# A change to a kernel

A Trainium2 kernel in raw Bass. Each change is traced through the code before it is run; then its result is given, and at the end why.

## The inputs

From the reference program:

~~~python
D_MODEL = 1024
BATCH = 1
SEQ = 256
DEPTH = 2
N_CONV_LAYERS = DEPTH // 2
N_ATTN_LAYERS = DEPTH - N_CONV_LAYERS
N_HEADS = 8
HEAD_DIM = D_MODEL // (2 * N_HEADS)
V_HEAD_DIM = 2 * HEAD_DIM
CONV_WIDTH = 31
FFN_CONV_WIDTH = 3
D_FF = ((8 * D_MODEL // 3 + 255) // 256) * 256
N_BUCKETS = 32
MAX_DISTANCE = 128
MAX_EXACT = N_BUCKETS // 2
Q_BLOCK = 128
EPS = 1e-6
N_MIXERS = 2
CHUNK = 64
RMS_EPS = 1e-6
RWKV_HEAD = 64
RWKV_HEADS = D_MODEL // RWKV_HEAD
DECAY_LORA = max(32, int(round(1.8 * D_MODEL ** 0.5 / 32)) * 32)
A_LORA = max(32, int(round(1.8 * D_MODEL ** 0.5 / 32)) * 32)
GATE_LORA = max(32, int(round(0.6 * D_MODEL ** 0.8 / 32)) * 32)
GN_EPS = 64e-5
N_SHIFT_MIX = 6
SGU_BLOCK = 128
D_SGU = D_MODEL
SGU_GROUPS = 8
SGU_GROUP_DIM = D_SGU // SGU_GROUPS
LN_EPS = 1e-5
D_FF_2 = -(-8 * D_MODEL // (3 * 256)) * 256
N_A = (DEPTH + 1) // N_MIXERS + (0 if N_MIXERS == 2 else 0)
N_B = DEPTH // N_MIXERS
_drawn_inputs = setup_inputs
def setup_inputs(seed=0):
    out = dict(first_inputs(seed))
    for name, value in second_inputs(seed + 1).items():
        if name != "x":
            out[name + "_2"] = value
    return out
def setup_inputs(seed=0):
    import zlib
    import numpy as np
    out = dict(_drawn_inputs(seed))
    spreads = {}
    factors = {'cm_b1': 2.966, 'rwkv_gn_b_2': 3.584, 'sgu_b_in_2': 4.847, 'sgu_ln_b_2': 8.0}
    for name, (base, spread) in spreads.items():
        noise = np.random.default_rng([zlib.crc32(name.encode()), seed]).standard_normal(out[name].shape)
        drawn = base * np.exp(spread * noise) if base else spread * noise
        out[name] = __import__('jax').numpy.asarray(drawn.astype(out[name].dtype))
    for name, factor in factors.items():
        out[name] = (out[name] * factor).astype(out[name].dtype)
    return out
~~~

## The kernel

This version passes the check below. Parts that the changes do not touch are left out, as marked.

~~~python
from contextlib import ExitStack
import math
import numpy as np
import concourse.bass as bass
from concourse import mybir
F32 = mybir.dt.float32
F32R = mybir.dt.float32r
ALU = mybir.AluOpType
ACT = mybir.ActivationFunctionType
AX_X = mybir.AxisListType.X
ds = bass.ds
P = 128
D = 1024
T = 256
DC = D // P
# ... lines 16 to 20 left out
HEADS = 8
# ... lines 22 to 27 left out
RH = 16
RN = 64
# ... lines 30 to 93 left out
CONSTS = [("ident", P), ("ones", P), ("eps", 3), ("heads", P), ("before", P), ("upto", P),
# ... lines 95 to 102 left out
def constants():
    s, t = np.arange(P)[:, None], np.arange(P)[None, :]
    out = np.zeros((P, NCONST), np.float32)
    def put(name, value):
        out[:value.shape[0], CCOL[name]:CCOL[name] + value.shape[1]] = value
    put("ident", np.eye(P))
    put("ones", np.ones((P, P)))
    put("heads", (s // RN == t // RN) * 1.0)
# ... lines 111 to 117 left out
    put("half_row", (np.arange(30)[None, :] == 14 + s // RN) * 1.0)
# ... lines 119 to 121 left out
def program(nc, w8, w11, wmod, par, con, xin, relb, crow, lora_in, lora_out, sgu_ws, sgu_bs, out):
    scratch = nc.dram_tensor("rel_bias_rows", (HEADS, 384), F32, kind="Internal").ap()
    with ExitStack() as ctx:
        used = {}
        def S(name):
            if name not in used:
                used[name] = ctx.enter_context(nc.semaphore(name))
            return used[name]
        base = nc.sbuf_base + (-nc.sbuf_base) % 32
        top = [base]
        def fixed(name, shape, dt=F32):
            n = 4 * int(np.prod(shape[1:]))
            t = nc.alloc_sbuf_tensor_at(name, shape, dt, offset=top[0])
# ... lines 135 to 146 left out
        root = fixed("root", [P, 2, T])
        inv = fixed("inv", [P, 2, T])
# ... lines 149 to 158 left out
        products = fixed("products", [P, 256])
# ... lines 160 to 162 left out
        def at(place, name, shape, dt=F32, plus=0):
            return nc.alloc_sbuf_tensor_at(name, shape, dt, offset=arena + (int(place * F) + plus) // 32 * 32)
# ... lines 165 to 172 left out
        modraw = at(5, "modraw", [P, SLOTS, D], plus=8 * FC * T)
        cond = at(13, "cond", [P, D])
        modlate, modlast = at(0, "modlate", [P, 2, D]), at(5, "modlast", [P, 2, D])
# ... lines 176 to 187 left out
        VT = at(10, "VT", [P, 2, D])
        bias = at(11, "bias", [P, HEADS, T])
        biasrev = at(12, "biasrev", [P, HEADS, T])
        pr = at(2, "pr", [P, 2, 2, T], plus=4096)
        aa = at(3, "aa", [P, 2, T])
        aT = at(3, "aT", [P, 2, T], plus=2048)
        O = at(4, "O", [P, HEADS, T])
        H = at(1, "H", [P, DC, T + 1])
        XX = at(0, "XX", [P, DC, T])
        RH2 = at(4, "RH2", [P, DC, T], F32R)
        RL2 = at(5, "RL2", [P, DC, T], F32R)
        xs = at(9, "xs", [P, DC, T]), at(7, "xs_a", [P, DC, T]), at(8, "xs_g", [P, DC, T])
        l1 = at(10, "l1", [P, DC, 2 * LORA + 2 * P])
        l2 = at(12, "l2", [P, 3, D])
        R_ = at(8, "R_", [P, DC, T])
        K_ = at(6, "K_", [P, DC, T])
        V_ = at(7, "V_", [P, DC, T])
        W_ = at(9, "W_", [P, DC, T])
        A_ = at(7, "A_", [P, DC, T])
        G_ = at(10, "G_", [P, DC, T])
        cum = at(0, "cum", [P, 2 * DC, P + 1])
        E1 = at(1, "E1", [P, 2 * DC, P + 1])
        E2 = cum
        KK = at(13, "KK", [P, DC, T])
        BON = at(6, "BON", [P, DC, T])
        AR = at(11, "AR", [P, DC, 2, 2, P])
        Bt_ = at(9, "Bt_", [P, DC, T])
        Kt_ = at(13, "Kt_", [P, DC, T])
# ... lines 216 to 222 stand in the diff
        TTd = nc.alloc_sbuf_tensor_at("TTd", [P, MAT, BLK], F32, offset=root_at)
        U = nc.alloc_sbuf_tensor_at("U", [P, BLK, BLK], F32, offset=xt_at)
        Tm = at(0, "Tm", [P, MAT, 2 * BLK])
        TT = at(2, "TT", [P, MAT, P])
        half = 2 * 4 * UW
        VR = nc.alloc_sbuf_tensor_at("VR", [P, 2, D], F32, offset=hi_at)
        Btok = nc.alloc_sbuf_tensor_at("Btok", [P, 2, D], F32, offset=lo_at)
        X32 = nc.alloc_sbuf_tensor_at("X32", [P, MAT, BLK], F32, offset=hi_at + half)
        X64 = (nc.alloc_sbuf_tensor_at("X64a", [P, RH, 2 * BLK], F32, offset=hi_at + half + 4096),
               at(1, "X64b", [P, RH, 2 * BLK], plus=4096))
        Zs = (nc.alloc_sbuf_tensor_at("Zs_a", [P, 2, 4, RN], F32, offset=hi_at + half + 8192),
              nc.alloc_sbuf_tensor_at("Zs_b", [P, 2, 4, RN], F32, offset=hi_at + half))
        Us = (nc.alloc_sbuf_tensor_at("Us_a", [P, 2, 4, RN], F32, offset=lo_at + half + 8192),
              nc.alloc_sbuf_tensor_at("Us_b", [P, 2, 4, RN], F32, offset=hi_at + half + 2048))
        apk = (nc.alloc_sbuf_tensor_at("apk_a", [P, 2, 4, 2 * P], F32, offset=lo_at + half),
               at(4, "apk_b", [P, 2, 4, 2 * P]))
        apb = (nc.alloc_sbuf_tensor_at("apb_a", [P, 2, 4, P], F32, offset=xt_at),
               at(5, "apb_b", [P, 2, 4, P]))
        G2 = at(13, "G2", [P, DC, T])
        SZ = nc.alloc_sbuf_tensor_at("SZ", [P, RH, RN], F32, offset=root_at)
        Us_ = at(5, "Us_", [P, DC, T])
        Vs_ = at(6, "Vs_", [P, DC, T])
        VNT = at(7, "VNT", [P, 2, DC, P])
        wsr = at(8, "wsr", [P, DC, P])
        wsT = at(8, "wsT", [P, DC, P], plus=4096)
        bsb = at(9, "bsb", [P, DC, P])
        ps01, ps23, ps45 = (ctx.enter_context(nc.psum_tensor(n, [P, 1024], F32)) for n in ("ps01", "ps23", "ps45"))
        PS = [x[:, 512 * n:512 * (n + 1)] for x in (ps01, ps23, ps45) for n in range(2)]
# ... lines 251 to 259 left out
        ident, ones, heads_ones = const("ident"), const("ones"), const("heads")
# ... lines 261 to 278 left out
        def rows_of(b):
            return slice(RN * (b % 2), RN * (b % 2 + 1))
# ... lines 281 to 320 left out
        def _(sp):
            sp.dma_start(cond[:], crow.to_broadcast([P, D])).then_inc(S("c_landed"), 16)
# ... lines 323 to 338 left out
            def distance_biases():
                sp.wait_ge(S("bias_rows"), 1)
                sp.dma_start(scratch, xt[0:HEADS].rearrange("p a t -> p (a t)")[:, 0:384]).then_inc(S("rows_stored"), 16)
                sp.wait_ge(S("rows_stored"), 16)
                sp.wait_ge(mod_done, LATE_MODS)
                skewed = bass.AP(tensor=scratch.tensor, offset=0, ap=[[1, P], [384, HEADS], [1, T]])
# ... lines 345 to 349 left out
            def gating_weights():
                sp.wait_ge(evac_done, START["sgu_v"])
                sp.dma_start(wsr[:], sgu_ws.rearrange("p (g j) -> p g j", g=DC)).then_inc(S("late_landed"), 16)
                sp.dma_start(bsb[:].rearrange("p g i -> p (g i)"), sgu_bs.to_broadcast([P, D])
# ... lines 354 to 394 left out
        def _(pe):
            def keep_busy(n, bank, width=T):
                for _ in range(n):
                    pe.matmul(PS[bank][:, 0:width], ones, con_sb[:, 0:width], start=True, stop=True)
# ... lines 399 to 410 left out
            def layer(name, oh, ol, between=None, peel_first=False, fresh=False, after_chunk=None, beside=0):
                kt, start = TILES[name], START[name]
                down = kt == KT_DOWN
                def body(i, last):
                    for r in range(SLOTS):
                        u = start + 4 * i + r
                        k0 = kt * (r % 2) if down else 0
                        bank = PS[r - r % 2 if down else r]
                        pe.wait_ge(lo_made, u + 1)
                        if not (fresh and isinstance(i, int) and i == 0):
                            wait(pe, evac_done, u - 3)
                        elif r == 0:
                            pe.wait_ge(evac_done, start)
                        for k in range(kt):
                            if r == 0 or (down and r == 1):
                                pe.wait_ge(S("hidden_split") if down else operand_ready, ready_at[name] + k0 + k + 1)
                            w = slice(k * P, (k + 1) * P)
                            first = k == 0 and (not down or r % 2 == 0)
                            final = k == kt - 1 and (not down or r % 2 == 1)
                            pe.matmul(bank[:, 0:T], lo[:, r, w], oh[:, k0 + k], start=first, stop=False)
                            pe.matmul(bank[:, 0:T], hi[:, r, w], ol[:, k0 + k], start=False, stop=False)
                            ins = pe.matmul(bank[:, 0:T], hi[:, r, w], oh[:, k0 + k], start=False, stop=final)
                            if after_chunk and isinstance(i, int) and i == 0 and r == 0:
                                after_chunk(k)
                            if beside and isinstance(i, int) and i == 0 and r == 0 and k < kt - 1:
                                keep_busy(1, 7, beside)
                        ins.then_inc(mm_done, 1)
                        if between:
                            between(i, r)
# ... lines 440 to 447 stand in the diff
            def norm(n):
                sum_chunks(S("xsq_ready"), DC * n, SQ, T, S("xstat_done"))
            def first_layer(name, n):
                def stat(k):
                    pe.wait_ge(S("xsq_ready"), DC * n + k + 1)
                    return pe.matmul(STAT[:, T:2 * T], ones, Y[:, k], start=(k == 0), stop=(k == DC - 1))
                def after_chunk(k):
                    if k >= 2:
                        stat(k - 2)
                def between(i, r):
                    if isinstance(i, int) and i == 0 and r == 0:
                        stat(DC - 2)
                        stat(DC - 1).then_inc(S("xstat_done"), 1)
                layer(name, OH, OL, between, peel_first=True, fresh=True, after_chunk=after_chunk)
            def out_layer(name, oh, ol, n, then):
                layer(name, oh, ol)
                pe.wait_ge(S("sq_added"), (DC - 2) * (n + 1))
                pe.matmul(STAT[:, 0:T], ones, SQ[:, 0], start=True, stop=False)
                pe.wait_ge(S("ysq_ready"), DC * (n + 1))
                pe.matmul(STAT[:, 0:T], ones, SQ[:, DC - 1], start=False, stop=True).then_inc(S("ystat_done"), 1)
                keep_busy(then, 7)
            pe.wait_ge(con_landed, 16)
            norm(0)
            pe.wait_ge(mod_done, 11)
            keep_busy(14, 7)
            layer("conv_up", OH, OL, between_conv_units)
            keep_busy(5, 6)
# ... lines 475 to 479 left out
            keep_busy(2, 0)
# ... lines 481 to 484 left out
            keep_busy(9, 0)
            out_layer("conv_down", OH, OL, 0, 0)
            pe.wait_ge(S("late_landed"), 32)
            pe.matmul(PS[6][0:HEADS, 0:384], small[0:32, 16:24], con_sb[0:32, CCOL["bucket"]:CCOL["bucket"] + 384],
                      start=True, stop=True).then_inc(S("rows_done"), 1)
            keep_busy(8, 7)
            norm(1)
            keep_busy(8, 7)
# ... lines 493 to 496 left out
            def transposes(count, src, banks, base):
                for g in range(count):
                    if g >= len(banks):
                        pe.wait_ge(S("turned_copied"), base + g - len(banks) + 1)
                    for q in range(4):
                        ins = pe.transpose(PS[banks[g % len(banks)]][:, q * P:(q + 1) * P], src(g, q), ident)
# ... lines 503 to 509 left out
            NA = 2 * HEADS
            def scores(n):
# ... lines 512 to 518 left out
                for c in range(2):
                    ins = pe.matmul(PS[2 * (n % 2) + c][:, 0:nk], ident, bias[:, h, T - nk:T], start=False, stop=True)
                ins.then_inc(S("att_scores"), 1)
            pe.wait_ge(S("att_scaled"), 1)
            scores(0)
            for n in range(NA + 2):
                if n + 1 < NA:
                    scores(n + 1)
                if 1 <= n <= NA:
                    m = n - 1
                    pe.wait_ge(S("att_probs"), m + 1)
                    if m == 1:
                        pe.wait_ge(S("lam_ready"), 1)
                    wait(pe, S("aT_copied"), m - 1)
                    for kb in range(m % 2 + 1):
                        ins = pe.transpose(PS[4 + m % 2][:, kb * P:(kb + 1) * P], aa[:, m % 2, kb * P:(kb + 1) * P], ident)
                    ins.then_inc(S("aT_done"), 1)
                if n >= 2:
                    m = n - 2
                    pe.wait_ge(S("aT_copied"), m + 1)
                    wait(pe, S("o_copied"), m - 1)
                    for kb in range(m % 2 + 1):
                        ins = pe.matmul(PS[6 + m % 2][:, 0:P], VT[:, kb, (m // 2) * P:(m // 2 + 1) * P],
                                        aT[:, m % 2, kb * P:(kb + 1) * P], start=(kb == 0), stop=(kb == m % 2))
                    ins.then_inc(S("pv_done"), 1)
            for c in range(HEADS):
                pe.wait_ge(S("osq_ready"), c + 1)
                w = CCOL["whole_row"] + 7 - c
                ins = pe.matmul(PS[0][0:HEADS, 0:T], con_sb[:, w:w + HEADS], SQ[:, c], start=(c == 0), stop=(c == HEADS - 1))
            ins.then_inc(S("ostat_done"), 1)
            keep_busy(4, 7)
# ... lines 550 to 556 stand in the diff
            keep_busy(8, 7)
            layer("ffn1_up", OH, OL, peel_first=True, beside=P)
            out_layer("ffn1_down", GH, GL, 3, 10)
            norm(4)
            keep_busy(20, 7)
            def half_sums(dst, src, c):
                w = CCOL["half_row"] + 14 - 2 * c
                return pe.matmul(dst, con_sb[:, w:w + RH], src, start=(c == 0), stop=(c == DC - 1))
            def spread_halves(dst, head_rows, rows, c):
                return pe.matmul(dst, head_rows[:, c * P:(c + 1) * P], rows, start=True, stop=True)
            def kk_sum(c):
                pe.wait_ge(S("kksq_ready"), c + 1)
                half_sums(PS[4][0:RH, 0:T], (root, inv)[c % 2][:, 0], c).then_inc(S("kk_summed"), 1)
            def kk_sums(i, r):
                if 4 * i + r:
                    kk_sum(4 * i + r - 1)
            layer("rw_k", OH, OL, kk_sums, peel_first=True, beside=P)
            pe.wait_ge(S("late_landed"), 64)
            pe.wait_ge(evac_done, START["rw_k"] + 6)
            for k in range(DC):
                for j in range(2):
                    pe.wait_ge(S("xs_ready"), DC * j + k + 1)
                    ins = pe.matmul(PS[j][LORA * j:LORA * (j + 1), 0:T], l1[:, k, LORA * j:LORA * (j + 1)], xs[j][:, k],
                                    start=(k == 0), stop=(k == DC - 1))
                    if k == DC - 1:
                        ins.then_inc(S("lora1_done"), 1)
# ... lines 583 to 590 left out
            for j in range(3 * DC):
                bank = PS[5 + j % 3]
                wait(pe, S("lora2_used"), j - 2)
                if j < 2 * DC:
# ... lines 595 to 597 left out
                    ins = pe.matmul(bank[:, 0:T], l2[rows, 0, c * P:(c + 1) * P], root[rows, 0], start=True, stop=True)
                else:
                    c = j - 2 * DC
                    pe.wait_ge(S("lora1_used"), 4)
                    pe.matmul(bank[:, 0:T], l2[:, 1, c * P:(c + 1) * P], root[:, 1], start=True, stop=False)
                    ins = pe.matmul(bank[:, 0:T], l2[:, 2, c * P:(c + 1) * P], inv[:, 0], start=False, stop=True)
                ins.then_inc(S("lora2_done"), 1)
            def kk_spreads(i, r):
                k = 4 * i + r
                if k == 0:
                    pe.wait_ge(S("lora2_used"), 3 * DC)
                    pe.wait_ge(S("kkinv_ready"), 1)
                    pe.wait_ge(S("head_rows_made"), 1)
                for c in range(3 * k, min(3 * k + 3, DC)):
                    wait(pe, S("kk_ready"), c - 2)
                    spread_halves(PS[5 + c % 3][:, 0:T], head_rows_k, inv[0:RH, 1], c).then_inc(S("kk_spread"), 1)
# ... lines 614 to 650 left out
            for g in range(8):
                wait(pe, S("rwt_copied"), g - 3)
                for q in range(4):
                    ins = pe.transpose(PS[g % 4][:, q * P:(q + 1) * P], rw_src(g, q), ident)
# ... lines 655 to 673 left out
            def first_x(tb):
                pe.wait_ge(S("tm_made"), 1)
                for n in range(RH * tb, RH * (tb + 1)):
                    for p, (a, m) in enumerate(HALVES):
                        ins = pe.matmul(PS[2 * tb + p][m:m + BLK, (n % RH) * BLK:(n % RH + 1) * BLK], AT[a:m, n, m:m + BLK],
                                        Tm[a:m, n, 0:BLK], start=True, stop=True)
                ins.then_inc(S("level_done"), 1)
            def first_t(tb):
# ... lines 682 to 684 left out
                for n in range(RH * tb, RH * (tb + 1)):
                    to = slice((n % RH) * BLK, (n % RH + 1) * BLK)
# ... lines 687 to 692 left out
            def second_x(tb):
# ... lines 694 to 696 left out
                for n in range(RH * tb, RH * (tb + 1)):
                    ins = pe.matmul(PS[2 * tb + (n % RH) // 8][RN:P, (n % 8) * RN:(n % 8 + 1) * RN], AT[0:RN, n, RN:P],
                                    Tm[0:RN, n], start=True, stop=True)
                ins.then_inc(S("level_done"), 1)
            def second_t(tb):
# ... lines 702 to 705 left out
                for n in range(RH * tb, RH * (tb + 1)):
                    ins = pe.matmul(PS[2 * tb + (n % RH) // 8][0:RN, (n % 8) * RN:(n % 8 + 1) * RN], X64[tb][RN:P, n % RH],
                                    TT[RN:P, n, RN:P], start=True, stop=True)
# ... lines 709 to 711 left out
            def z_part(k):
# ... lines 713 to 716 left out
                for b in (g, g + 1):
                    for q in range(4):
                        v = VR[:, tb, head(b, q) * RN:(head(b, q) + 1) * RN]
                        dst = bank_of(k)[:, (4 * (b % 2) + q) * RN:(4 * (b % 2) + q + 1) * RN]
                        ins = pe.matmul(dst, apk[k % 2][:, b % 2, q, 0:P], v, start=True, stop=(tb == 0))
                        if tb:
                            ins = pe.matmul(dst, AR[:, 4 * (b // 2) + q, 1, 0], SZ[:, head(b, q)], start=False, stop=True)
                ins.then_inc(S("z_done"), 1)
            def u_part(k):
# ... lines 726 to 730 left out
                for b in (g, g + 1):
                    for q in range(4):
                        ins = pe.matmul(bank_of(k)[:, (4 * (b % 2) + q) * RN:(4 * (b % 2) + q + 1) * RN],
                                        TT[:, RH * tb + 4 * b + q], Zs[k % 2][:, b % 2, q], start=True, stop=True)
                ins.then_inc(S("u_done"), 1)
            def y_part(k):
                tb, g = PAIRS[k]
                pe.wait_ge(S("u_copied"), k + 1)
                for q in range(4):
                    at_q = [(b, rows_of(b), head(b, q), bank_of(k)[rows_of(b), q * P:(q + 1) * P]) for b in (g, g + 1)]
                    for b, rows, h, dst in at_q:
                        pe.matmul(dst, Us[k % 2][:, b % 2, q], apb[k % 2][:, b % 2, q], start=True, stop=False)
                    for b, rows, h, dst in at_q:
                        ins = pe.matmul(dst, VR[:, tb, h * RN:(h + 1) * RN], apk[k % 2][:, b % 2, q, P:2 * P],
                                        start=False, stop=(tb == 0))
                    if tb:
                        for b, rows, h, dst in at_q:
                            ins = pe.matmul(dst, SZ[:, h], AR[:, 4 * (b // 2) + q, 1, 1], start=False, stop=True)
                ins.then_inc(S("yc_done"), 1)
            def state_part(k):
                g = PAIRS[k][1]
                pe.wait_ge(S("yc_copied"), k + 1)
                for q in range(4):
                    at_q = [(b, head(b, q), bank_of(k)[rows_of(b), q * RN:(q + 1) * RN]) for b in (g, g + 1)]
                    for b, h, dst in at_q:
                        pe.matmul(dst, Btok[:, 0, h * RN:(h + 1) * RN], Us[k % 2][:, b % 2, q], start=True, stop=False)
                    for b, h, dst in at_q:
                        ins = pe.matmul(dst, Btok[:, 1, h * RN:(h + 1) * RN], VR[:, 0, h * RN:(h + 1) * RN],
# ... lines 759 to 763 left out
            keep_busy(14, 7)
            first_x(0)
            keep_busy(1, 7)
            first_x(1)
            keep_busy(2, 7)
            first_t(0)
            keep_busy(1, 7)
# ... lines 771 to 785 left out
            pe.wait_ge(S("apb_made"), 6)
            pair_gram(2)
            z_part(1)
            state_part(0)
            u_part(1)
            pe.wait_ge(S("apb_made"), 8)
            pair_gram(3)
            y_part(1)
            z_part(2)
            state_part(1)
            pe.wait_ge(S("apb_made"), 10)
            for g, p in enumerate((0, 1, 4, 5)):
                pe.wait_ge(S("bp_ready"), 2 * g + 2)
                pe.matmul(PS[p][:, :], heads_ones, BON[:, 2 * g:2 * g + 2].rearrange("p c t -> p (c t)"),
                          start=True, stop=True).then_inc(S("bpsum_done"), 1)
            z_part(3)
            u_part(2)
            u_part(3)
            y_part(2)
            y_part(3)
            pe.wait_ge(S("bon_by_v"), 4)
            pe.wait_ge(S("yc_copied"), 4)
            for g in range(4):
                pe.matmul(PS[g][:, :], heads_ones, Yc[:, 2 * g:2 * g + 2].rearrange("p c t -> p (c t)"),
                          start=True, stop=True).then_inc(S("gnsum_done"), 1)
            for c in range(DC):
# ... lines 812 to 826 stand in the diff
            first_layer("sgu_v", 6)
            pe.wait_ge(S("late_landed"), 96)
            transposes(2, lambda g, q: wsr[:, 4 * g + q], (6, 7), 4)
            def gate_sums(i, r):
                if 4 * i + r == 0:
                    pe.wait_ge(evac_done, START["sgu_u"])
                    for c in range(DC):
                        ins = pe.matmul(STAT[:, 0:T], ones, Vs_[:, c], start=(c == 0), stop=(c == DC - 1))
                    ins.then_inc(S("sv_sum"), 1)
                if 4 * i + r == 3:
                    pe.wait_ge(S("turned_copied"), 6)
                    for c in range(DC):
                        pe.wait_ge(S("svsq_ready"), c + 1)
                        ins = pe.matmul(PS[6][:, 0:T], ones, SQ[:, c], start=(c == 0), stop=(c == DC - 1))
                    ins.then_inc(S("sv_var"), 1)
            layer("sgu_u", OH, OL, gate_sums, peel_first=True)
            keep_busy(8, 0)
            pe.wait_ge(S("vn_ready"), DC)
            transposes(4, lambda g, q: Vs_[:, 4 * (g % 2) + q, (g // 2) * P:(g // 2 + 1) * P], (4, 5, 6, 7), 6)
            keep_busy(4, 0)
            pe.wait_ge(S("turned_copied"), 10)
            pe.wait_ge(S("wsT_ready"), 1)
            for g in range(DC):
                wait(pe, S("sgu_used"), g - 1)
                for n in range(2):
                    ins = pe.matmul(PS[6 + g % 2][:, n * P:(n + 1) * P], VNT[:, n, g], wsT[:, g], start=True, stop=True)
# ... lines 853 to 857 left out
        def _(act):
# ... lines 859 to 874 left out
            def copy_out(dst, func=ACT.Copy, b=None, scale=1.0):
                def evacuate(i, r, u):
                    act.wait_ge(mm_done, u + 1)
                    c = 4 * i + r
                    o = dst[:].rearrange("p c t -> p (c t)")[:, ds(T * c, T)]
# ... lines 880 to 910 left out
            def take_root(dst, sums, mean, e, summed, count, done):
                act.wait_ge(summed, count)
                act.activation(dst, sums, ACT.Sqrt, scale=mean, bias=e).then_inc(done, 1)
# ... lines 914 to 919 left out
            def late_root(n):
                take_root(root[:, 1], STAT[:, T:2 * T], 1 / D, eps, S("xstat_done"), n + 1, S("xroot_ready"))
            def residual(n):
                take_root(root[:, 0], STAT[:, 0:T], 1 / D, eps, S("ystat_done"), n + 1, S("yroot_ready"))
            def x_root(n):
# ... lines 925 to 928 left out
                take_root(root[:, 1], STAT[:, T:2 * T], 1 / D, eps, S("xstat_done"), n + 1, S("xroot_ready"))
            def norm(n, shifts=()):
                if n:
                    x_root(n)
                for dst, shift, base in shifts:
                    for c in range(DC):
                        act.wait_ge(S("ht_ready"), base + c + 1)
                        if shift is None:
                            ins = act.activation(dst[:, c], HT[:, c], ACT.Copy)
                        else:
                            ins = act.activation(dst[:, c], HT[:, c], ACT.Identity, bias=mods[:, shift + c:shift + c + 1])
# ... lines 940 to 973 left out
            def diagonals(c, q):
                wait(act, S("taps_done"), c - 1)
                for j in range(PE_TAPS):
                    ins = act.activation(diags[:, q, j], ident, ACT.Copy, scale=par_sb[:, ds(COL["cm_dw"] + j * DC + c, 1)])
# ... lines 978 to 998 left out
            take_root(root[:, 0], PS[6][:, 0:T], 1 / D, eps, S("cv_var"), 1, S("stage_root"))
# ... lines 1000 to 1027 left out
            NA = 2 * HEADS
# ... lines 1029 to 1051 left out
            take_root(root[0:HEADS, 0], PS[0][0:HEADS, 0:T], 1 / P, eps[0:HEADS], S("ostat_done"), 1, S("stage_root"))
# ... lines 1053 to 1062 left out
            def mixed_hi(n, dst, chunks):
                for c in chunks:
                    act.wait_ge(S("xt_ready"), DC * n + c + 1)
                    act.activation(dst[:, c], xt[:, c % 4], ACT.Copy).then_inc(S("xh_ready"), 1)
            mixed_hi(0, OH, range(DC))
            def keys_out(i, r, u):
# ... lines 1069 to 1071 left out
                act.activation((root, inv)[k % 2][:, 0], PS[r][:, 0:T], ACT.Square, scale=col("k_k", k)
# ... lines 1073 to 1079 left out
            act.activation(root[0:LORA, 0], PS[0][0:LORA, 0:T], ACT.Tanh).then_inc(S("lora1_used"), 1)
            act.wait_ge(S("lora1_done"), 2)
            act.activation(root[LORA:P, 0], PS[1][LORA:P, 0:T], ACT.Copy).then_inc(S("lora1_used"), 1)
# ... lines 1083 to 1085 left out
            act.activation(root[:, 1], PS[2][:, 0:T], ACT.Sigmoid).then_inc(S("lora1_used"), 1)
            act.wait_ge(S("lora1_done"), 4)
            act.activation(inv[:, 0], PS[3][:, 0:T], ACT.Sigmoid).then_inc(S("lora1_used"), 1)
            for j in range(3 * DC):
                act.wait_ge(S("lora2_done"), j + 1)
                src = PS[5 + j % 3][:, 0:T]
                if j == 2 * DC:
                    act.activation(inv[0:RH, 1], PS[4][0:RH, 0:T], ACT.Sqrt).then_inc(S("stage_root"), 1)
# ... lines 1094 to 1132 left out
            for g in range(8):
                act.wait_ge(S("rwt_done"), g + 1)
                dst = (VR if g < 4 else Btok)[:, (g % 4) // 2, (g % 2) * 512:(g % 2 + 1) * 512]
                act.activation(dst, PS[g % 4][:, :], ACT.Copy).then_inc(S("rwt_copied"), 1)
# ... lines 1137 to 1143 left out
            for tb in range(2):
                act.wait_ge(S("level_done"), tb + 1)
                act.activation(X32[BLK:2 * BLK, RH * tb:RH * (tb + 1)], blocks_of(PS[2 * tb], slice(BLK, 2 * BLK), BLK), ACT.Copy
                               ).then_inc(S("level_by_act"), 1)
            act.wait_ge(S("level_by_act"), 1)
            for tb in range(2):
                n = slice(RH * tb, RH * (tb + 1))
# ... lines 1151 to 1156 left out
            for tb in range(2):
                act.wait_ge(S("level_done"), tb + 5)
                act.activation(X64[tb][RN:P, 0:8], blocks_of(PS[2 * tb], slice(RN, P), RN), ACT.Copy
# ... lines 1160 to 1164 left out
            for tb in range(2):
                act.wait_ge(S("level_done"), tb + 7)
                act.activation(TT[0:RN, RH * tb:RH * tb + 8, RN:P], blocks_of(PS[2 * tb], slice(0, RN), RN), ACT.Copy
# ... lines 1168 to 1203 left out
            take_root(root[0:RH, 0], PS[4][0:RH, 0:T], 1 / RN, gn_eps[0:RH], S("gnvar_done"), 1, S("stage_root"))
# ... lines 1205 to 1214 left out
            def gelu_out(dst, first, k):
                act.wait_ge(S("gelu_input"), first + k + 1)
                act.activation(dst[:, k], tmp[:, k % 4, 0], ACT.Gelu, bias=col("sgu_b_in", (DC if dst is Vs_ else 0) + k)
# ... lines 1218 to 1226 left out
            def gate_norm(i, r, u):
# ... lines 1228 to 1233 left out
                if k == 4:
                    take_root(root[:, 0], PS[6][:, 0:T], 1 / D, ln_eps, S("sv_var"), 1, S("stage_root"))
# ... lines 1236 to 1254 left out
        def _(dve):
# ... lines 1256 to 1284 left out
            def invert(dst, src, rooted, count):
                dve.wait_ge(rooted, count)
                chain.link(dve.reciprocal(dst, src))
            def residual(n, next_gain=None):
                invert(inv[:, 0], root[:, 0], S("yroot_ready"), n + 1)
                pairs = DC // 2
                def scale(p):
                    dve.tensor_tensor(Y[:, 2 * p:2 * p + 2], Y[:, 2 * p:2 * p + 2],
                                      inv[:, 0].unsqueeze(1).to_broadcast([P, 2, T]), ALU.mult).then_inc(S("y_scaled"), 1)
# ... lines 1294 to 1319 left out
            def late_inverse(n):
                invert(inv[:, 1], root[:, 1], S("xroot_ready"), n + 1)
# ... lines 1322 to 1330 left out
            def norm(n, uses):
                if n:
                    invert(inv[:, 1], root[:, 1], S("xroot_ready"), n + 1)
                for gain, h, l, shift in uses:
                    for c in range(DC + 2):
                        if c < DC:
                            stt(out=HT[:, c], in0=X[:, c], scalar=gain(c), in1=inv[:, 1], op0=ALU.mult, op1=ALU.mult
# ... lines 1338 to 1360 left out
            for m in range(MOD_START):
                if m == 4:
                    dve.memset(upad[:, :, 0:PAD], 0.0).then_inc(S("upad_zero"), 1)
                if m == 9:
# ... lines 1365 to 1367 left out
                    invert(inv[:, 1], root[:, 1], S("xroot_ready"), 1)
# ... lines 1369 to 1375 left out
            def first_norm(c):
                stt(out=HT[:, c], in0=X[:, c], scalar=ngain[:, 0, c:c + 1], in1=inv[:, 1], op0=ALU.mult, op1=ALU.mult
# ... lines 1378 to 1416 left out
            for c in range(DC):
                stt(out=cv[:, c], in0=STAT[:, 0:T], scalar=-1 / D, in1=cv[:, c], op0=ALU.mult, op1=ALU.add
                    ).then_inc(S("cv_centred"), 1)
            invert(inv[:, 0], root[:, 0], S("stage_root"), 1)
            for c in range(DC):
                stt(out=cv[:, c], in0=cv[:, c], scalar=col("cm_ln_g", c), in1=inv[:, 0], op0=ALU.mult, op1=ALU.mult
# ... lines 1423 to 1433 left out
            dve.tensor_tensor(xt[0:HEADS].rearrange("p a t -> p (a t)")[:, 0:384], PS[6][0:HEADS, 0:384],
                              con_sb[0:HEADS, CCOL["future"]:CCOL["future"] + 384], ALU.add).then_inc(S("bias_rows"), 1)
# ... lines 1436 to 1457 left out
            def glu_up(name, n):
                def evacuate(i, r, u):
# ... lines 1460 to 1466 left out
                    dve.tensor_tensor(tmp[:, 0, q], PS[r - 1][:, 0:T], inv[:, 1], ALU.mult).then_inc(S("gate_scaled"), 1)
                    dve.tensor_tensor(tmp[:, 1, q], PS[r][:, 0:T], inv[:, 1], ALU.mult).then_inc(evac_done, 2)
# ... lines 1469 to 1481 left out
            def normed_out(dst, k):
                dve.wait_ge(mm_done, START["att_v" if dst is V else "att_k"] + k + 1)
                dve.tensor_tensor(dst[:, k], PS[k % 4][:, 0:T], inv[:, 1], ALU.mult).then_inc(evac_done, 1)
# ... lines 1485 to 1492 left out
            def queries_input(i, r, u):
                c = 4 * i + r
                normed_out(K, c)
                stt(out=HT[:, c], in0=X[:, c], scalar=ngain[:, 2, c:c + 1], in1=inv[:, 1], op0=ALU.mult, op1=ALU.mult
# ... lines 1497 to 1516 left out
            NA = 2 * HEADS
            rs = small[:, 24:28]
            for n in range(NA + 1):
# ... lines 1520 to 1527 left out
                if n >= 1:
# ... lines 1529 to 1531 left out
                    chain.link(dve.reciprocal(rs[:, 2 * s:2 * s + 2], small[:, 12 + 2 * s:14 + 2 * s]))
# ... lines 1533 to 1543 left out
            dve.reciprocal(inv[0:HEADS, 0], root[0:HEADS, 0]).then_inc(S("oinv_ready"), 1)
# ... lines 1545 to 1559 left out
            invert(inv[:, 1], root[:, 1], S("xroot_ready"), 5)
            chain.add(dve.memset(H[:, :, 0:1], 0.0))
            def mixed(dst, j, c, sem):
                stt(out=dst, in0=XX[:, c], scalar=col("mix", DC * j + c), in1=H[:, c, 1:], op0=ALU.mult, op1=ALU.add
# ... lines 1564 to 1570 left out
            for p in range(DC // 2 + 1):
                c = 2 * p
                if c < DC:
                    for k in (c, c + 1):
                        stt(out=H[:, k, 1:], in0=X[:, k], scalar=col("norm_g2", k), in1=inv[:, 1], op0=ALU.mult, op1=ALU.mult
# ... lines 1576 to 1619 left out
            for g in range(4):
                js = slice(4 * g, 4 * g + 4)
                dve.tensor_tensor(cum[:, js], cum[:, js], mid[:, 0, js].unsqueeze(2).to_broadcast([P, 4, P + 1]), ALU.subtract
                                  ).then_inc(S("cum_ready"), 1)
            dve.wait_ge(S("stage_root"), 3)
            chain.link(dve.tensor_scalar(inv[0:RH, 1], inv[0:RH, 1], 1e-12, None, ALU.max))
            dve.reciprocal(inv[0:RH, 1], inv[0:RH, 1]).then_inc(S("kkinv_ready"), 1)
# ... lines 1627 to 1673 left out
            def solve_steps(first, end):
                for s in range(first, end):
                    k, m = s + 1, BLK - 1 - s
                    t = products[:, 0:m * k].rearrange("p (t c) -> p t c", c=k)
                    chain.link(dve.tensor_tensor(t, Ld[:, k:, s].unsqueeze(2).to_broadcast([P, m, k]),
                                                 U[:, s, 0:k].unsqueeze(1).to_broadcast([P, m, k]), ALU.mult))
# ... lines 1680 to 1705 left out
            both = con_sb[:, CCOL["before"]:CCOL["before"] + 2 * P].unsqueeze(1).to_broadcast([P, 2, 2 * P])
            def over_heads(m):
                return m.unsqueeze(1).to_broadcast([P, 4, P])
# ... lines 1709 to 1717 left out
            def half_masks(h):
                for b in range(2):
# ... lines 1720 to 1723 left out
                    dve.tensor_tensor(apb[0][:, b, two], PS[5 + 2 * b][:, 0:T].rearrange("p (q t) -> p q t", q=2),
                                      const("upto").unsqueeze(1).to_broadcast([P, 2, P]), ALU.mult).then_inc(S("apb_made"), 1)
            def state_out(k):
# ... lines 1727 to 1729 left out
                for b in (g, g + 1):
                    rows, first = rows_of(b), head(b, 0)
                    dve.tensor_tensor(SZ[rows, first:first + 7:2], PS[3 if k % 2 else 7][rows, 0:4 * RN].rearrange("p (q i) -> p q i", q=4),
                                      dec[rows, 4 * (b // 2):4 * (b // 2) + 4].unsqueeze(2).to_broadcast([RN, 4, RN]),
# ... lines 1734 to 1740 left out
            def third_block(tb):
                dve.wait_ge(S("level_done"), tb + 3)
                level_copy(TT[2 * BLK:3 * BLK, RH * tb:RH * (tb + 1), 3 * BLK:], PS[2 * tb + 1], slice(2 * BLK, 3 * BLK), BLK)
            def second_x_out(tb):
                dve.wait_ge(S("level_done"), tb + 5)
                level_copy(X64[tb][RN:P, 8:], PS[2 * tb + 1], slice(RN, P), RN)
            def second_t_out(tb):
                dve.wait_ge(S("level_done"), tb + 7)
                level_copy(TT[0:RN, RH * tb + 8:RH * (tb + 1), RN:], PS[2 * tb + 1], slice(0, RN), RN)
            for tb in range(2):
                dve.wait_ge(S("level_done"), tb + 1)
                level_copy(X32[3 * BLK:, RH * tb:RH * (tb + 1)], PS[2 * tb + 1], slice(3 * BLK, P), BLK)
# ... lines 1753 to 1763 left out
            gram_masks(1, 3)
            gram_masks(2, 0)
            gram_masks(2, 1)
            state_out(0)
            for c in range(DC):
                stt(out=BON[:, c], in0=R_[:, c], scalar=col("r_k", c), in1=K_[:, c], op0=ALU.mult, op1=ALU.mult
                    ).then_inc(S("bp_ready"), 1)
            gram_masks(3, 2)
            gram_masks(3, 3)
            state_out(1)
            for g, p in enumerate((0, 1, 4, 5)):
                dve.wait_ge(S("bpsum_done"), g + 1)
                b = BON[:, 2 * g:2 * g + 2].rearrange("p c t -> p (c t)")
                dve.tensor_tensor(b, PS[p][:, :], V_[:, 2 * g:2 * g + 2].rearrange("p c t -> p (c t)"), ALU.mult
                                  ).then_inc(S("bon_by_v"), 1)
            for c in range(DC):
                dve.wait_ge(S("bon_by_v"), c // 2 + 1)
                chain.add(stt(out=BON[:, c], in0=BON[:, c], scalar=col("gn_b", c), in1=G_[:, c], op0=ALU.add, op1=ALU.mult))
            for g in range(4):
                dve.wait_ge(S("gnsum_done"), g + 1)
                y = Yc[:, 2 * g:2 * g + 2].rearrange("p c t -> p (c t)")
                stt(out=y, in0=PS[g][:, :], scalar=-1 / RN, in1=y, op0=ALU.mult, op1=ALU.add).then_inc(S("gn_centred"), 1)
            for r in range(LEAD, SLOTS):
                weights_lo("rw_v", COUNT["rw_v"] // SLOTS - 1, r, KT)
            dve.wait_ge(S("g_scaled"), DC)
            for g in range(4):
                dve.wait_ge(S("gnsq_ready"), g + 1)
                chain.add(dve.tensor_tensor(Yc[:, 2 * g:2 * g + 2], Yc[:, 2 * g:2 * g + 2], G2[:, 2 * g:2 * g + 2], ALU.mult))
            dve.wait_ge(S("stage_root"), 4)
            dve.reciprocal(inv[0:RH, 0], root[0:RH, 0]).then_inc(S("gninv_ready"), 1)
            chain.sync()
            for p in range(DC // 2 + 1):
                two = slice(2 * p, 2 * p + 2)
                if p < DC // 2:
                    dve.wait_ge(S("gn_spread"), 2 * p + 2)
                    y = Yc[:, two].rearrange("p c t -> p (c t)")
                    dve.tensor_tensor(y, y, PS[5 + p % 3][:, :], ALU.mult).then_inc(S("gn_scaled"), 1)
                    dve.wait_ge(S("gn_scaled"), p + 1)
                    dve.tensor_tensor(Yc[:, two], Yc[:, two], BON[:, two], ALU.add).then_inc(S("yg_ready"), 1)
                if p >= 1:
                    last = slice(2 * p - 2, 2 * p)
                    oh_count[0] += 2
                    dve.wait_ge(S("oh_ready"), oh_count[0])
                    dve.tensor_tensor(OL[:, last], Yc[:, last], OH[:, last].bitcast(F32), ALU.subtract
                                      ).then_inc(operand_ready, 2)
            layer("rw_out")
            residual(4, par_gain("norm_g2", 2 * DC))
            glu_up("glu0_up", 5)
            layer("glu0_down")
            residual(5, par_gain("norm_g2", 4 * DC))
            def gelu_input(k, start):
                dve.wait_ge(mm_done, start + k + 1)
                dve.wait_ge(evac_done, start + k - 3)
                dve.tensor_tensor(tmp[:, k % 4, 0], PS[k % 4][:, 0:T], inv[:, 1], ALU.mult).then_inc(S("gelu_input"), 1)
            def gating_out(i, r, u):
                k = 4 * i + r
                if k == 1:
                    late_inverse(6)
                    gelu_input(0, START["sgu_v"])
                if k:
# ... lines 1824 to 1831 left out
            def gate_norm(i, r, u):
                k = 4 * i + r
                gelu_input(k, START["sgu_u"])
                if k == 1:
                    dve.wait_ge(S("sv_sum"), 1)
                    for c in range(DC):
                        stt(out=Vs_[:, c], in0=STAT[:, 0:T], scalar=-1 / D, in1=Vs_[:, c], op0=ALU.mult, op1=ALU.add
                            ).then_inc(S("sv_centred"), 1)
                if k == 4:
                    invert(inv[:, 0], root[:, 0], S("stage_root"), 5)
                if k in (5, 6):
                    for c in range(4 * (k - 5), 4 * (k - 5) + 4):
                        stt(out=Vs_[:, c], in0=Vs_[:, c], scalar=col("sgu_ln_w", c), in1=inv[:, 0], op0=ALU.mult, op1=ALU.mult
                            ).then_inc(S("v_scaled"), 1)
            layer("sgu_u", gate_norm, peel_all=True)
            for g in range(DC):
                dve.wait_ge(S("spatial_done"), g + 1)
                t = xt[:, g % 2].rearrange("p (n i) -> p n i", n=2)
                dve.tensor_tensor(t, PS[6 + g % 2][:, 0:T].rearrange("p (n i) -> p n i", n=2),
                                  bsb[:, g].unsqueeze(1).to_broadcast([P, 2, P]), ALU.add).then_inc(S("sgu_used"), 1)
# ... lines 1852 to 1859 left out
            layer("glu1_down")
            residual(7)
        @block.gpsimd
        def _(pool):
            def add_up(n):
                for c in range(1, DC - 1):
                    pool.wait_ge(S("ysq_ready"), DC * n + c + 1)
                    wait(pool, S("sq_added"), (DC - 2) * n + c - 1)
                    pool.tensor_tensor(SQ[:, 0], SQ[:, 0], SQ[:, c], ALU.add).then_inc(S("sq_added"), 1)
            flatH, flatL = (x[:].rearrange("p c t -> p (c t)") for x in (GH, GL))
            def split_hidden(k):
                def step(i, q):
                    pair = FC * k + 2 * i + q
                    pool.wait_ge(S("prod_made"), pair + 1)
                    pool.tensor_copy(flatH[:, ds(2 * T * i + q * T, T)], tmp[:, 3, q]).then_inc(S("hidden_hi"), 1)
                    pool.wait_ge(S("hidden_hi"), pair + 1)
                    pool.tensor_tensor(flatL[:, ds(2 * T * i + q * T, T)], tmp[:, 3, q],
                                       flatH[:, ds(2 * T * i + q * T, T)].bitcast(F32), ALU.subtract
                                       ).then_inc(S("hidden_split"), 1)
                with pool.Fori(0, FC // 2) as i:
                    for q in range(2):
                        step(i, q)
            add_up(0)
            split_hidden(0)
            add_up(1)
            add_up(2)
# ... lines 1886 to 1893 stand in the diff
            pool.memset(U[:], 0.0).then_inc(S("u_started"), 1)
            pool.wait_ge(S("u_started"), 1)
            pool.memset(U[:].rearrange("p t c -> p (t c)")[:, 0:BLK * BLK:BLK + 1], 1.0).then_inc(S("u_started"), 1)
            pool.wait_ge(S("kt_made"), 4)
            pool.memset(Tm[0:BLK, :, BLK:], 0.0).then_inc(S("zeros_made"), 1)
            pool.wait_ge(mm_done, START["rw_out"])
            for n, corner in enumerate((TT[2 * BLK:, :, 0:2 * BLK], TT[BLK:2 * BLK, :, 0:BLK], TT[3 * BLK:, :, 2 * BLK:3 * BLK])):
                pool.wait_ge(S("zeros_made"), n + 1)
                pool.memset(corner, 0.0).then_inc(S("zeros_made"), 1)
            pool.wait_ge(S("level_done"), 4)
            pool.wait_ge(S("diag_placed"), 3)
            pool.wait_ge(S("level_by_dve"), 5)
            pool.wait_ge(S("zeros_made"), 4)
            pool.memset(SZ[:], 0.0).then_inc(S("zeros_made"), 1)
            pool.wait_ge(S("level_done"), 6)
            pool.wait_ge(S("zeros_made"), 5)
            make_head_rows(head_rows_y[:])
            add_up(4)
            split_hidden(2)
            add_up(5)
            add_up(6)
            split_hidden(3)
            add_up(7)
def _columns(x):
    x = np.asarray(x).reshape(-1)
    return x.reshape(-1, P).T
def _units(w, order, parts):
    k, n = w.shape
# ... lines 1922 to 1925 left out
def kernel(**inputs):
# ... lines 1927 to 1944 left out
    wmod = np.concatenate([w.reshape(D, 6 * DC, P).transpose(1, 2, 0) for w in a["mod_w"]])
# ... lines 1946 to 1961 left out
    arrays = {
# ... lines 1963 to 1967 left out
        "crow": a["c"].reshape(1, D),
# ... lines 1969 to 1975 left out
    for name, x in arrays.items():
        x = np.ascontiguousarray(x)
        sent[f"in_{name}"] = x
        args.append(nc.dram_tensor(f"in_{name}", x.shape, mybir.dt.from_np(x.dtype), kind="ExternalInput").ap())
# ... lines 1980 to 1983 left out
    return np.ascontiguousarray(got.reshape(P, DC, T).transpose(2, 1, 0).reshape(1, T, D))
~~~

## The check

Each version is built for the chip and then run in the instruction-level simulator with its race detector on. The run must end, and the outputs must be finite and agree with the reference within bounds. A version can fail by a data race, a semaphore race, a deadlock, NaN or inf, wrong values, a read of memory that it has not written, or a refusal by the build. The simulator fills memory that was never written with NaN and refuses most reads of bytes that still belong to an earlier tile.

## Change 1, to the kernel above

~~~diff
--- before.py
+++ after.py
@@ -216,7 +216,7 @@
         Yc = at(1, "Yc", [P, DC, T])
         GQ = at(9, "GQ", [P, DC, T])
         head_rows_k = xt[0:RH].rearrange("p a t -> p (a t)")
-        head_rows_y = at(0, "head_rows_y", [RH, D])
+        head_rows_y = at(0, "head_rows_y", [P, D])
         BLK, NB, MAT = 32, 4, 2 * RH
         AT = at(4, "AT", [P, MAT, P])
         Ld = nc.alloc_sbuf_tensor_at("Ld", [P, BLK, BLK], F32, offset=root_at)
@@ -440,8 +440,6 @@
                 bodies(pe, name, body, peel_first=(start == 0) or peel_first)
             def sum_chunks(ready, base, src, columns, done):
                 for c in range(DC):
-                    if base and c:
-                        keep_busy(1, 7)
                     pe.wait_ge(ready, base + c + 1)
                     ins = pe.matmul(STAT[:, columns:columns + T], ones, src[:, c], start=(c == 0), stop=(c == DC - 1))
                 ins.then_inc(done, 1)
@@ -550,7 +548,7 @@
             pe.wait_ge(S("oinv_ready"), 1)
             for c in range(HEADS):
                 wait(pe, S("o_normed"), c - 2)
-                pe.matmul(PS[1 + c % 3][:, 0:T], ident[0:HEADS, c:c + 1].to_broadcast([HEADS, P]), inv[0:HEADS, 0],
+                pe.matmul(PS[1 + c % 3][:, 0:T], ident[:, c:c + 1].to_broadcast([P, P]), inv[:, 0],
                           start=True, stop=True).then_inc(S("o_spread"), 1)
             out_layer("att_out", OH, OL, 2, 10)
             norm(3)
@@ -812,15 +810,15 @@
                 pe.wait_ge(S("gnsq_ready"), c // 2 + 1)
                 ins = half_sums(PS[4][0:RH, 0:T], GQ[:, c], c)
             ins.then_inc(S("gnvar_done"), 1)
-            keep_busy(5, 7)
+            keep_busy(9, 7)
             pe.wait_ge(S("gninv_ready"), 1)
             pe.wait_ge(S("head_rows_made"), 2)
             for c in range(DC):
                 wait(pe, S("gn_scaled"), c // 2 - 2)
-                spread_halves(PS[5 + c // 2 % 3][:, c % 2 * T:(c % 2 + 1) * T], head_rows_y, inv[0:RH, 0], c
-                              ).then_inc(S("gn_spread"), 1)
+                pe.matmul(PS[5 + c // 2 % 3][:, c % 2 * T:(c % 2 + 1) * T], head_rows_y[:, c * P:(c + 1) * P], inv[:, 0],
+                          start=True, stop=True).then_inc(S("gn_spread"), 1)
                 if c % 2:
-                    keep_busy(1, 0)
+                    keep_busy(2, 0)
             out_layer("rw_out", OH, OL, 4, 13)
             first_layer("glu0_up", 5)
             out_layer("glu0_down", GH, GL, 5, 13)
@@ -1886,8 +1884,9 @@
             split_hidden(1)
             add_up(3)
             def make_head_rows(dst):
+                n = dst.shape[0]
                 pool.tensor_copy(dst.rearrange("p (h i) -> p h i", h=RH),
-                                 ident[0:RH, 0:RH].unsqueeze(2).to_broadcast([RH, RH, RN])).then_inc(S("head_rows_made"), 1)
+                                 ident[0:n, 0:RH].unsqueeze(2).to_broadcast([n, RH, RN])).then_inc(S("head_rows_made"), 1)
             pool.wait_ge(operand_ready, ready_at["rw_v"] + DC)
             make_head_rows(head_rows_k)
             pool.wait_ge(S("kk_ready"), DC)
~~~

### Trace

1. The diff, hunk by hunk.
 - `head_rows_y` goes from `[RH, D]` to `[P, D]`, still at place 0, still 4096 bytes per partition; partitions 16 to 127 are new.
 - `sum_chunks` loses `keep_busy(1, 7)` for nonzero base and c: only junk matmuls into `PS[7]`.
 - Attention norm: stationary operand `ident[:, c:c+1].to_broadcast([P, P])` and moving operand `inv[:, 0]`, so K goes from 8 to 128. Banks 1 to 3 and `o_spread` are unchanged.
 - Group norm: `keep_busy(5, 7)` becomes 9; the spread becomes K = 128 with `head_rows_y` and `inv[:, 0]`; `keep_busy(1, 0)` becomes 2.
 - `make_head_rows` takes `n = dst.shape[0]` and copies `ident[0:n, 0:RH]`.

2. Removed junk matmuls in `sum_chunks`. `keep_busy` has no `then_inc`, so no count changes. Each call wrote bank 7 with start and stop both true, and the neighbouring sum goes to `STAT[:, columns:columns + T]` with its own start at c = 0. The waits `pe.wait_ge(ready, base + c + 1)` stay. Could a reader need the junk? No printed reader takes junk from bank 7: `state_out`, `half_masks` and the lora loop read bank 7 after real matmuls. Closed.

3. Attention matmul, arithmetic. For head c, the stationary operand is 1 on partition c and 0 on the other 127, for every one of 128 columns. The output is inv[c, t] plus 127 products 0 × inv[k, t]. It is right only if partitions 8 to 127 of `inv[:, 0]` are written and finite. The DVE writes only `inv[0:HEADS, 0]` here. Who wrote the others? `invert(inv[:, 0], root[:, 0], S("stage_root"), 1)` in the conv norm writes all 128 partitions, then `residual(0)` and `residual(1)` do it again through `invert(inv[:, 0], root[:, 0], S("yroot_ready"), n + 1)`. Each is a reciprocal of sqrt(mean + eps), finite. The aliases of `inv` at `root_at` (`Ld`, `TTd`, `SZ`) belong to the later RWKV part. The printed attention lines write `inv` only in rows 0 to 7 of half 0. So the zeros hold.

4. Ordering of that wider read. The earlier full writes are on DVE, linked through `chain.link`, and used by residual work whose results the PE consumed for the next layers. The PE then waits `oinv_ready` 1. The next full write of `inv[:, 0]` is in `residual(2)`, behind `yroot_ready` 3, behind `ystat_done` 3, which `out_layer("att_out", ..., 2, 10)` raises after these matmuls. The Trainium skill's TensorE page has matmuls start and complete in program order, so the increment covers the reads. Shapes: 128 × 128 stationary, 128 × 256 moving, output 128 × 256 fp32, 1 KiB in one bank. Legal.

5. Group norm matmul, contents of `inv[:, 0]` on partitions 16 to 127. `root` is 2 × 256 × 4 = 2048 bytes and `inv` is declared next; `SZ` at `root_at` is 16 × 64 × 4 = 4096 bytes, taking `root_at` as the address of `root` (its line is left out). `inv[:, 0]` is then bytes 2048 to 3071, that is `SZ[:, 8]` to `SZ[:, 11]`. These partitions hold state values, not the sigmoid written earlier. Are they written? `pool.memset(SZ[:], 0.0)` fills all 128 partitions; `state_out(0)` and `state_out(1)` add finite states on `rows_of(b)`. They are finite: the states enter `y_part(2)` and `y_part(3)` through `SZ[:, h]`, and a NaN there would already reach the output. Stale but finite values then.

6. Is the weight on those partitions zero? `head_rows_y[:]` has shape[0] = 128, so n = 128 and the source is `ident[0:128, 0:16]` broadcast to `[128, 16, 64]`. For k ≥ 16, ident[k, h] with h < 16 is 0. For k < 16 it is the old pattern: column h·64 + i is 1 at k = h. For chunk c = 0 columns 0..127 select rows 0 and 1; for c = 3, rows 6 and 7; for c = 7, rows 14 and 15. The sum is the same as before plus zeros. For `head_rows_k`, an AP on `xt[0:RH]`, n = 16, so the key version is unchanged.

7. Ordering of the `SZ` bytes against the new read. The latest write there, `state_out(1)`, feeds the PE's `z_part(3)` with heads 8 to 15, and the following DVE reciprocal raises `gninv_ready`. The wait lines of `z_part` are left out, but the original product with `SZ` already depends on them. The next writer of `inv[:, 0]` on all partitions is `residual(4)`, behind `ystat_done` 5, raised in `out_layer("rw_out", ..., 4, 13)` after the spreads. ACT's `take_root(root[0:RH, 0], ...)` touches `root` only.

8. The wider write of `head_rows_y`: does it destroy live data on partitions 16 to 127? Place 0 also holds `cum`/`E2` and `Tm` (32 × 64 × 4 = 8192 bytes); the new write covers matrices 0 to 15 of `Tm`. Printed readers of `Tm`: `first_x` takes `Tm[a:m, n, 0:BLK]`, `second_x` takes `Tm[0:RN, n]`, and `first_t`'s matmul lines are left out. The counts: `first_x` raises `level_done` to 2, `first_t` to 4 (`third_block` waits tb + 3), `second_x` to 6 (`second_x_out` waits tb + 5), `second_t` to 8. Pool waits `pool.wait_ge(S("level_done"), 6)` before the copy. All PE reads in the first three stages are finished by then, by the completion order cited in step 4. `second_t` reads `X64` and `TT`, at place 2 or elsewhere.

9. Could another engine still be writing `Tm` rows 16 to 127? The initial parts are covered by `tm_made`, which `first_x` awaits, and later parts of rows 0 to 63 must precede `second_x`, which reads all 64 columns of them. Pool also waits `diag_placed` 3 and `zeros_made` 5. `cum` was read over all partitions, and the old write already overlaid its first 16 partitions. `X64b` and `Yc` start at place 1; `apk_b` and `apb_b` are at places 4 and 5. No printed line puts a later tile on these bytes before the spread. The layout lines 176 to 187 are left out.

10. Pool core hazard. The GPSIMD page warns that successive Pool instructions are not a barrier when partitions cross cores. The copy reads only `ident` and writes each partition from its own source partition. The wait on `zeros_made` 5 covers earlier memsets. The Pool copy has no PSUM operand. The reader waits `head_rows_made` 2, reached only after both copies. Closed.

11. Extra junk matmuls. `keep_busy(9, 7)` repeats a bank 7 write at a point where five already stand, with no wait among them; orderings against DVE readers of bank 7 are the same, and the next real user is the PE itself for c = 4 and 5 (5 + 2 = 7). The loop calls hit bank 0 at c = 1, 3, 5, 7. Bank 0's last read is DVE's centring for g = 0, which precedes the squares summed into `gnvar_done` and thus `gninv_ready`. The first `rw_out` unit starts bank 0 with `start=first`, after all junk. No accumulation group is open in bank 0 then. Closed.

12. Weighing. No count changed, the operands are legal, and the added partitions are multiplied by zeros. The riskiest new access is the read of `inv[16:128, 0]`, which really holds `SZ` states; `pool.memset(SZ[:], 0.0)` and the zero rows from `ident[0:n, 0:RH]` close it. Second is the wider Pool write over `Tm`, closed by `level_done` 6. What remains is a left-out use of place 0 or `inv` confined to high partitions. The forecast is that the version passes.

Verdict before the run: it passes the check (chance of passing: 90 in 100).

### Result

The version read memory that it had not written, or went out of bounds.

~~~text
RuntimeError: Attempt to read data for sbuf tensor inv_56 (id: 13) accessed memory that's potentially conflicting with
  - SZ_140 (line 242, 
~~~

## Trying a fix

The message, cut after "line 242,", refuses a read through `inv` of bytes last written as `SZ`. Line 242 allocates `SZ`; 56, 140 and 13 are name suffixes and an id. If `root_at` is the address of `root`, as is likely, `SZ[:, 8]` to `SZ[:, 11]` are `inv[:, 0]`. `pool.memset(SZ[:], 0.0)` and `state_out` write them; the later reciprocal replaces partitions 0 to 15 only. The group-norm spread, widened from `inv[0:RH, 0]` to `inv[:, 0]`, reads the rest. The attention spread runs before any `SZ` write. A repair must write all 128 partitions through `inv` after the last `SZ` read and before the reciprocal. A memset after the `gnsum_done` waits does so, keeps K = 128, and starts at partition 0.

~~~diff
--- before.py
+++ after.py
@@ -1788,4 +1788,5 @@
                 dve.wait_ge(S("gnsq_ready"), g + 1)
                 chain.add(dve.tensor_tensor(Yc[:, 2 * g:2 * g + 2], Yc[:, 2 * g:2 * g + 2], G2[:, 2 * g:2 * g + 2], ALU.mult))
+            chain.link(dve.memset(inv[:, 0], 0.0))
             dve.wait_ge(S("stage_root"), 4)
             dve.reciprocal(inv[0:RH, 0], root[0:RH, 0]).then_inc(S("gninv_ready"), 1)
~~~

The memset gives partitions 16 to 127 zeros owned by `inv`, and `chain.link` likely orders it before the reciprocal, whose `gninv_ready` releases the PE. `y_part(3)`, the last printed reader of `SZ`, precedes the `gnsum_done` matmuls that DVE has awaited. No space is added. The new risks are the left-out body of `chain`, whose own count grows by one, and a race from the wider `head_rows_y` that this error hid. Both look small. Chance of passing: 88 in 100.

The patched version passed the check.

The run confirms that a full write through `inv` before the reciprocal makes the read legal; the patched version was not run on a chip. Rows 16 to 127 now meet zero weights as zeros written through `inv`, so the refused read is gone; by the code the sum was already right without the memset, so on a chip the patch would change no result and only quiets the check. It keeps the whole change and adds one linked DVE write. The try's "must" was too strong: going back to `inv[0:RH, 0]` and `[RH, D]` rows, as in the version before the change, would also avoid the read, but would give up this part of the change. The try guessed at the left-out `root_at` and `chain`. The run tested the wider `head_rows_y` only together with the rest, and no other printed place needs the same repair.

## Why change 1 failed

The deciding rule is in the check's own text: the simulator refuses most reads of bytes that still belong to an earlier tile, and the zero factors did not excuse this matmul's read. Before the change the moving operand was `inv[0:RH, 0]`, exactly the rows that the reciprocal had just written under the name `inv`, so the leftovers of `SZ` in the other rows were never read.

By the code, a chip would multiply finite `SZ` states by zeros and get the same sum, so only the checker objects (not run).

The trace in hindsight. Step 5 went wrong. It found the overlap and then closed it with "Stale but finite values then." It assumed that written, finite and multiplied by zero was enough, and tested for NaN only. The check states a second condition, on whose bytes are read, and with `root_at` taken as the address of `root`, as step 5 took it, the printed lines show that it fails before any run.

Step 12 repeated the error: the memset it names as closing the risk is one of the writes that give the bytes to `SZ`. It also placed the remaining doubt in left-out uses, though the accesses at fault stood in printed lines.

Step 7 ordered the accesses but never asked under which name the last write was made. Its "heads 8 to 15" rests on `head` and `PAIRS`, which are not printed. Step 3 did ask who wrote the extra rows under the name `inv`, and the patched version keeps that attention matmul and passes, so that part holds.

To carry over. When a matmul's contraction is widened to partitions that zero weights should cancel, find the last writer of every added partition and the tensor name it wrote under; under this checker, finite bytes left by an overlapping tensor are still a refused read.
